# A change to a kernel

A Trainium2 kernel in Tile. Each change is traced through the code before it is run; then its result is given, and at the end why.

## The inputs

From the reference program:

~~~python
D_MODEL = 1024
BATCH = 1
SEQ = 1024
DEPTH = 2
D_MIX = D_MODEL
DN_HEADS = 4
DN_HEAD_DIM = 128
DN_WIDTH = DN_HEADS * DN_HEAD_DIM
DN_CONV = 4
CHUNK = 64
SC_WIDTH = D_MIX - DN_WIDTH
SC_GROUPS = 4
SC_GROUP_DIM = SC_WIDTH // SC_GROUPS
SC_CONV = 3
D_FF = ((8 * D_MODEL + 3 * 256 - 1) // (3 * 256)) * 256
W_IN_COLS = 4 * DN_WIDTH + 2 * DN_HEADS + 3 * SC_WIDTH
EPS = 1e-6
kernel_name = 'hybrid_gdn_shortconv_swiglu'
_drawn_inputs = setup_inputs
def setup_inputs(seed: int = 0) -> dict:
    key = jax.random.key(seed)
    ks = jax.random.split(key, 16)
    f32 = jnp.float32
    def nrm(k, shape, scale):
        return jax.random.normal(k, shape, f32) * scale
    def gain(k, shape):
        return 1.0 + 0.02 * jax.random.normal(k, shape, f32)
    x = nrm(ks[0], (BATCH, SEQ, D_MODEL), 1.0)
    norm1_g = gain(ks[1], (DEPTH, D_MODEL))
    w_in = nrm(ks[2], (DEPTH, D_MODEL, W_IN_COLS), D_MODEL ** -0.5)
    dn_conv_w = nrm(ks[3], (DEPTH, DN_CONV, 3 * DN_WIDTH), DN_CONV ** -0.5)
    dn_a_log = jnp.log(jax.random.uniform(ks[4], (DEPTH, DN_HEADS), f32, 1.0, 16.0))
    dt = jnp.exp(jax.random.uniform(ks[5], (DEPTH, DN_HEADS), f32, math.log(1e-3), math.log(1e-1)))
    dn_dt_bias = dt + jnp.log(-jnp.expm1(-dt))
    dn_norm_g = gain(ks[6], (DEPTH, DN_HEAD_DIM))
    sc_conv_w = nrm(ks[7], (DEPTH, SC_CONV, SC_WIDTH), SC_CONV ** -0.5)
    sc_norm_g = gain(ks[8], (DEPTH, SC_WIDTH))
    w_out = nrm(ks[9], (DEPTH, D_MIX, D_MODEL), D_MIX ** -0.5)
    norm2_g = gain(ks[10], (DEPTH, D_MODEL))
    ffn_w_gate = nrm(ks[11], (DEPTH, D_MODEL, D_FF), D_MODEL ** -0.5)
    ffn_w_up = nrm(ks[12], (DEPTH, D_MODEL, D_FF), D_MODEL ** -0.5)
    ffn_w_down = nrm(ks[13], (DEPTH, D_FF, D_MODEL), D_FF ** -0.5)
    final_norm_g = gain(ks[14], (D_MODEL,))
    return {'x': x, 'norm1_g': norm1_g, 'w_in': w_in, 'dn_conv_w': dn_conv_w,
            'dn_a_log': dn_a_log, 'dn_dt_bias': dn_dt_bias, 'dn_norm_g': dn_norm_g,
            'sc_conv_w': sc_conv_w, 'sc_norm_g': sc_norm_g, 'w_out': w_out,
            'norm2_g': norm2_g, 'ffn_w_gate': ffn_w_gate, 'ffn_w_up': ffn_w_up,
            'ffn_w_down': ffn_w_down, 'final_norm_g': final_norm_g}
def setup_inputs(seed=0):
    import zlib
    import numpy as np
    out = dict(_drawn_inputs(seed))
    spreads = {}
    factors = {'dn_norm_g': 5.197, 'sc_norm_g': 3.296, 'norm2_g': 3.07, 'final_norm_g': 2.871}
    for name, (base, spread) in spreads.items():
        noise = np.random.default_rng([zlib.crc32(name.encode()), seed]).standard_normal(out[name].shape)
        drawn = base * np.exp(spread * noise) if base else spread * noise
        out[name] = __import__('jax').numpy.asarray(drawn.astype(out[name].dtype))
    for name, factor in factors.items():
        out[name] = (out[name] * factor).astype(out[name].dtype)
    return out
~~~

## The kernel

This version passes the check below. Parts that the changes do not touch are left out, as marked.

~~~python
from contextlib import ExitStack
import concourse.bass as bass
import concourse.tile as tile
from concourse import mybir
from concourse.masks import make_identity
from concourse._compat import with_exitstack
F32 = mybir.dt.float32
F32R = mybir.dt.float32r
I32 = mybir.dt.int32
AF = mybir.ActivationFunctionType
ALU = mybir.AluOpType
AX = mybir.AxisListType
PSUM = bass.MemoryType.PSUM
DRAM = bass.MemoryType.DRAM
P = 128
T = 1024
D = 1024
KD = D // P
HALF = 512
NH = 4
NC = T // P
DFF = 2816
NF = DFF // P
EPS = 1e-6
BASE = 32
LAG, TOK_LAG, SC_LAG, INV_LAG, GATE_LAG = 6, 36, 30, 110, 10
NHB = 32
QORD = ("P1", "P6", "P5", "P2", "P7", "P3", "P4")
ADDS = {"P1": (0,), "P6": (), "P5": (1, 3), "P2": (0,), "P7": (2, 3), "P3": (1,), "P4": (2,)}
BANKS = ("ch0", "ch1", "o0", "o1", "mm", "mm", "aux", "fx")
BT = {"P1": [("h", "h")] * 4, "P2": [("h", "h")] * 4, "P6": [("h", "h")] * 4, "P5": [("h", "h")] * 4,
      "P7": [("k", "q")] * 4, "P3": [("kdec", "v2")] * 4, "P4": [("U", "Y"), ("U", "Y"), ("row", "A"), ("row", "A")]}
BT2 = {"P1": [("h", "h")] * 3, "P5": [("h", "h")] * 3, "P2": [("h", "h")] * 3, "P6": [("h", "h")] * 3,
       "P7": [("k", "q")] * 3, "P3": [("kdec", "v2")] * 3, "P4": [("k", "q"), ("kdec", "v2"), ("h", "h")]}
STG = ("pre", "h", "pre", "h", "pre", "h")
GJ = 3
NG = 3
def dram_ap(t, offset, dims):
    a = t[:]
    return bass.AP(a.tensor, a.offset + offset, dims)
@with_exitstack
def tile_hybrid(ctx, tc, x, norm1_g, w_in, dn_conv_w, dn_a_log, dn_dt_bias, dn_norm_g,
# ... lines 43 to 45 left out
    V, S, G, PE = nc.vector, nc.scalar, nc.gpsimd, nc.tensor
    dma = nc.sync.dma_start
    DEPTH = norm1_g.shape[0]
    const = ctx.enter_context(tc.tile_pool(name="const", bufs=1))
    ring = ctx.enter_context(tc.tile_pool(name="ring", bufs=4))
    hpool = ctx.enter_context(tc.tile_pool(name="hpool", bufs=NHB))
    wp = ctx.enter_context(tc.tile_pool(name="wp", bufs=1))
    prep_ = ctx.enter_context(tc.tile_pool(name="prep", bufs=3))
    sm = ctx.enter_context(tc.tile_pool(name="sm", bufs=2))
    pp = ctx.enter_context(tc.tile_pool(name="pp", bufs=1, space=PSUM))
    SB = {"y": 2, "z": 4, "k": 4, "q": 4, "row": 2, "eta": 1, "sqp": 1, "kdec": 4, "v2": 4, "U": 4, "A": 4,
          "Y": 4, "ub": 1, "yb": 1, "tb": 1, "X": 1, "R": 2, "rr0": 1, "rr1": 1, "vn0": 1, "vn1": 1, "St": 6}
    PS = {"mm": 2, "fx": 1, "aux": 1, "ch0": 1, "ch1": 1, "o0": 1, "o1": 1}
    def sb(tag, name, shape=(P, HALF), dt=F32):
        if tag == "h":
            return hpool.tile([P, HALF], dt, tag=tag, name=name)
        if tag == "pre":
            t = prep_.tile([P, 16 + HALF], dt, tag=tag, name=name)
            return t[0:shape[0], 0:shape[-1]] if len(shape) == 2 else t[:, 0:HALF].rearrange("p (c i) -> p c i", i=shape[-1])
        return wp.tile(list(shape), dt, tag=tag, bufs=SB[tag], name=name)
    def ps_(tag, name, shape=(P, HALF)):
        return pp.tile(list(shape), F32, tag=tag, bufs=PS[tag], name=name)
    dram = ctx.enter_context(tc.tile_pool(name="dram", bufs=1, space=DRAM))
    ident = const.tile([P, P], F32, name="ident")
    make_identity(nc, ident)
    ones1 = const.tile([P, 1], F32, name="ones1")
    G.memset(ones1, 1.0)
    tri = const.tile([P, P], F32, name="tri")
    G.memset(tri, 1.0)
    G.affine_select(out=tri, in_=tri, compare_op=ALU.is_ge, fill=0.0, base=0,
                    pattern=[[1, P]], channel_multiplier=-1)
    n_st1 = DEPTH * (8 + 8 + 48)
    n_st2 = DEPTH * (1 + 12 + 4) + KD
    cst1 = const.tile([P, n_st1], F32, name="cst1")
    cst2 = const.tile([P, n_st2], F32, name="cst2")
    alog = const.tile([P, DEPTH, NH], F32, name="alog")
    dtb = const.tile([P, DEPTH, NH], F32, name="dtb")
    def c_norm1(l, k):
        return cst1[:, l * 8 + k:l * 8 + k + 1]
    def c_norm2(l, k):
        o = DEPTH * 8 + l * 8 + k
        return cst1[:, o:o + 1]
    def c_conv(l, j, c):
        o = DEPTH * 16 + l * 48 + j * 12 + c
        return cst1[:, o:o + 1]
    def c_og(l, k):
        o = l if k < 4 else DEPTH * 13 + l * 4 + (k - 4)
        return cst2[:, o:o + 1]
    def c_sconv(l, j, g):
        o = DEPTH + l * 12 + j * 4 + g
        return cst2[:, o:o + 1]
    xd = dram.tile([P, KD, T], F32, name="xd")
    od = [[dram.tile([P, HALF], F32, name=f"od{k}_{h}") for h in range(2)] for k in range(KD)]
    gd = dram.tile([32, P], F32, name="gd")
    USZ = 129 * 128
    ud = [dram.tile([4 * 129, 128], F32, name=f"ud{i}") for i in range(NH)]
    yd = [dram.tile([4 * 129, 128], F32, name=f"yd{i}") for i in range(NH)]
    wd = [dram.tile([4 * 129, 128], F32, name=f"wd{i}") for i in range(NH)]
    rd = dram.tile([32, P], F32, name="rd")
    hsd = [{q: dram.tile([P, HALF], F32, name=f"hs{p}_{q}") for q in (QORD if p < NG * GJ else QORD[:1] + QORD[3:4] + QORD[5:])}
           for p in range(NF // 2)]
    NB = P // BASE
    def full_ap(t):
        return dram_ap(t, 0, [[128, 128], [USZ, 4], [1, 128]])
    def diag_ap(t):
        return dram_ap(t, 0, [[USZ // NB, 4 * NB], [128, BASE], [1, BASE]])
    def rsqrt(xin, shape, name, stream):
        y = sm.tile(shape, F32, tag=f"rs_y_{stream}", bufs=2, name=f"y_{name}")
        t = sm.tile(shape, F32, tag=f"rs_t_{stream}", bufs=1, name=f"t_{name}")
        h = sm.tile(shape, F32, tag=f"rs_h_{stream}", bufs=1, name=f"h_{name}")
# ... lines 116 to 125 left out
        V.scalar_tensor_tensor(y, t, 1.5 * c, y, ALU.add, ALU.mult)
        return y
    def split_w(view, name, kd=KD, w=P, eng=None, tags=None):
        raw = ring.tile([P, kd, w], F32, tag="raw", bufs=3, name=f"raw_{name}")
        dma(raw, view)
        return split_raw(raw, name, eng, tags)
    def split_raw(raw, name, eng=None, tags=None):
        if tags:
            hi, lo = [sb(t, f"{p}_{name}", list(raw.shape), F32R) for t, p in zip(tags, ("hi", "lo"))]
        else:
            hi = ring.tile(list(raw.shape), F32R, tag="whi", bufs=3, name=f"hi_{name}")
            lo = ring.tile(list(raw.shape), F32R, tag="wlo", bufs=3, name=f"lo_{name}")
        S.copy(hi, raw)
        (eng or V).tensor_tensor(lo, raw, hi.bitcast(F32), ALU.subtract)
        return hi, lo
    last_mm = [None]
    def mm3(ps, w, m, n, tick=None):
        for k in range(n):
            for i, j in ((0, 0), (0, 1), (1, 0)):
                last_mm[0] = PE.matmul(ps, lhsT=w(k)[i], rhs=m(k)[j], start=k + i + j == 0, stop=k + i == n).ins
                if tick:
                    tick()
    def hpair(name, k):
        return [hpool.tile([P, HALF], F32R, tag="h", name=f"h{p}_{name}_{k}") for p in ("hi", "lo")]
    def row_r(ssq, name, stream="n"):
        m = sm.tile([P, 4], F32, tag="rr", bufs=2, name=f"rr_{name}")
        V.tensor_scalar(m, ssq, 1.0 / D, EPS, ALU.mult, ALU.add)
        y = sm.tile([P, 4], F32, tag="rowr", bufs=4, name=f"rowr_{name}")
        V.tensor_copy(y, rsqrt(m, [P, 4], name, stream))
        return y
    def make_h(xs, r, gain, bc, name):
        for c in range(4):
            PE.matmul(bc[:, c * P:(c + 1) * P], lhsT=r[:, c:c + 1].broadcast_to([P, P]), rhs=ident,
                      start=True, stop=True)
        res = []
        for k in range(KD):
            hi, lo = hpair(name, k)
            t = sb("z", f"ht_{name}_{k}")
            V.scalar_tensor_tensor(t, xs(k), gain(k), bc, ALU.mult, ALU.mult)
            S.copy(hi, t)
            (G if k % 2 else V).tensor_tensor(lo, t, hi.bitcast(F32), ALU.subtract)
            res.append((hi, lo))
        return res
    def wsl(w):
        return lambda k: (w[0][:, k, :], w[1][:, k, :])
    XT0 = ["U"] * 4 + ["row", "eta", "row", "sqp"]
    XT1 = ["Y"] * 4 + ["A"] * 4
    pre_w = {}
    def w_in_tile(l, c0, name, w=P):
        key = (l, name)
        if key not in pre_w:
            pre_w[key] = split_w(w_in[l][:, c0:c0 + w].rearrange("(k p) c -> p k c", p=P), name, w=w)
        return pre_w.pop(key)
    def w_in_early(l):
        raw = sm.tile([P, KD, 8], F32, tag="ba_raw", bufs=1, name=f"raw_ba{l}")
        dma(raw, w_in[l][:, 2048:2056].rearrange("(k p) c -> p k c", p=P))
        raws = []
        for c0, name, eng in ((512, f"k{l}_0", G), (0, f"q{l}_0", G), (1024, f"v{l}_0", G)):
            t = ring.tile([P, KD, P], F32, tag="raw", bufs=3, name=f"raw_{name}")
            dma(t, w_in[l][:, c0:c0 + P].rearrange("(k p) c -> p k c", p=P))
            raws.append((t, name, eng))
        def split():
            both = sm.tile([P, KD, 16], F32R, tag="w_ba", bufs=1, name=f"w_ba{l}")
            S.copy(both[:, :, 0:8], raw)
            G.tensor_tensor(both[:, :, 8:16], raw, both[:, :, 0:8].bitcast(F32), ALU.subtract)
            pre_w[l, "ba"] = both
            for t, name, eng in raws:
                pre_w[l, name] = split_raw(t, name, eng)
        return split
    st1 = sb("rr0", "st1", (n_st1, P))
    st2 = sb("rr1", "st2", (n_st2, P))
    xts = []
    for c in range(4):
        xt = sb(("ub", "yb")[c], f"xt_{c}", (P, D)) if c < 2 else \
            ring.tile([P, D], F32, tag=("whi", "wlo")[c - 2], bufs=3, name=f"xt_{c}")
        dma(xt, x[0, c * P:(c + 1) * P, :])
        xts.append(xt)
    split_early = w_in_early(0)
    dma(st1[0:DEPTH * 8, :], norm1_g.rearrange("l (k p) -> (l k) p", p=P))
# ... lines 205 to 217 left out
    XTB = ("ch0", "ch1", "o0", "o1")
    xT = [[sb(XT0[k], f"xT0_{k}") for k in range(KD)], [sb(XT1[k], f"xT1_{k}") for k in range(KD)]]
    ss = sm.tile([P, 4], F32, tag="ss0", name="ss0")
    s2x = sm.tile([P, 4, 2], F32, tag="ss1", bufs=1, name="ss1_0")
    for c, xt in enumerate(xts):
        for kk in range(2):
            sq = sb("v2", f"sq0_{c}_{kk}")
            S.activation(sq, xt[:, kk * HALF:(kk + 1) * HALF], AF.Square, accum_out=s2x[:, c, kk:kk + 1])
        for kk in range(2):
# ... lines 227 to 242 left out
    def x_half1():
        s2x = sm.tile([P, 4, 2], F32, tag="ss1", bufs=1, name="ss1_1")
        for c in range(4):
            for kk in range(2):
                sq = sb("v2", f"sq1_{c}_{kk}")
                S.activation(sq, xp[c][kk], AF.Square, accum_out=s2x[:, c, kk:kk + 1])
                ps = ps_(XTB[(c * 2 + kk) % 4], f"xtp1_{c}_{kk}", (P, 4, P))
# ... lines 250 to 253 left out
        ss = sm.tile([P, 4], F32, tag="ss0", name="ss0_1")
# ... lines 255 to 261 left out
    S.activation(alog, alog, AF.Exp)
    zero = sb("kdec", "zero", (P, 4, P))
    G.memset(zero, 0.0)
    for t in yd + wd:
        dma(full_ap(t), zero)
    for l in range(DEPTH):
        if True:
            w_l = w_in[l]
            hs = [h0, h1]
            sh4 = [P, 4, P]
            def aux(name, shape=(P, HALF)):
                return ps_("aux", name, shape)
            def fx(name, shape=(P, HALF)):
                return ps_("fx", name, shape)
            def bank(tag):
                return lambda name, shape: ps_(tag, name, shape)
            def wcols(c0, n=P):
                return w_l[:, c0:c0 + n].rearrange("(k p) c -> p k c", p=P)
            beta = sm.tile([P, NC, NH], F32, tag="beta", name=f"beta{l}", bufs=1)
            gcum = sm.tile([P, NC, NH], F32, tag="gcum", name=f"gcum{l}", bufs=1)
            neta = sm.tile([P, NC, NH], F32, tag="neta", name=f"neta{l}", bufs=1)
            ngl = sm.tile([P, NC, NH], F32, tag="ngl", name=f"ngl{l}", bufs=1)
            def ba():
# ... lines 285 to 296 left out
                tph = sm.tile([P, NC, 8], F32, tag="ba_tph", bufs=1, name=f"ba_tph{nm}")
                tp = sm.tile([P, NC, 8], F32, tag="ba_tp", bufs=1, name=f"ba_tps{nm}")
# ... lines 299 to 301 left out
                def st(tag):
                    return sm.tile(sh, F32, tag=f"ba_{tag}", bufs=1, name=f"{tag}{nm}")
# ... lines 304 to 328 left out
                grow = sm.tile([32, P], F32, tag="grow", bufs=1, name=f"grow{nm}")
# ... lines 330 to 335 left out
            def spawn(gen, lag=0):
                jobs.append([lag, gen])
            def move(job):
                with tc.issue_after(last_mm[0]):
                    try:
                        job[0] = next(job[1])
                    except StopIteration:
                        jobs.remove(job)
            def tick():
                for job in list(jobs):
                    job[0] -= 1
                    if job[0] <= 0:
                        move(job)
            def drain():
                while jobs:
                    move(min(jobs, key=lambda j: j[0]))
            def proj(w, half, name):
                ps = ps_("mm", f"ps_{name}")
                mm3(ps, wsl(w), lambda k: hs[half][k], KD, tick)
                return ps
            halos = {}
            def halo_of(key):
                if key not in halos:
                    halos[key] = sm.tile([P, 3], F32, tag=f"halo{key}", bufs=1, name=f"halo{key}_{l}")
                return halos[key]
# ... lines 361 to 379 left out
            def kvq(hd, half, ty):
                c0, ch = {"k": (512, 4), "q": (0, 0), "v": (1024, 8)}[ty]
                if (hd, ty) not in kvq_w:
                    kvq_w[hd, ty] = w_in_tile(l, c0 + hd * P, f"{ty}{l}_{hd}")
                nm = f"{ty}{l}_{hd}_{half}"
                ps = proj(kvq_w[hd, ty], half, nm)
                dst = sb({"v": "z"}.get(ty, ty), f"{ty}T_{nm}")
                conv_silu(ps, ch + hd, f"c{ty}{hd}", half, dst, nm)
                units.setdefault((hd, half), {})[ty] = dst
            def sumsq(ps, dst, nm):
                sq = sb("sqp", f"sq{nm}", sh4)
                for c in range(4):
                    S.activation(sq[:, c, :], ps[:, c, :], AF.Square, accum_out=dst[:, c:c + 1])
            def transposed(src, nm, bank):
                t = bank(nm, sh4)
                for c in range(4):
                    PE.transpose(t[:, c, :], src[:, c * P:(c + 1) * P], ident)
                return t
            def s8(tag, nm, bufs=2, n=8):
                return sm.tile([P, n], F32, tag=f"d_{tag}", bufs=bufs, name=f"{tag}_{nm}")
            def key_tok(hd, half):
                nm = f"{l}_{hd}_{half}"
                u, ss = units[hd, half], stat(hd)["ss"]
                ktok = transposed(u["k"], f"ktok_{nm}", aux)
                u["kdec"] = sb("kdec", f"kdec_{nm}", sh4)
                S.copy(u["kdec"], ktok)
                sumsq(ktok, ss[:, half * 4:half * 4 + 4], f"k_{nm}")
            def query_tok(hd, half):
                nm = f"{l}_{hd}_{half}"
                qtok = transposed(units[hd, half]["q"], f"qtok_{nm}", fx)
                sumsq(qtok, stat(hd)["ss"][:, 8 + half * 4:12 + half * 4], f"q_{nm}")
            stats_of = {}
            def stat(hd):
                if hd not in stats_of:
                    nm = f"{l}_{hd}"
                    stats_of[hd] = {"ss": s8("ss", nm, 2, 16), "gl": s8("gl", nm, 3)}
                return stats_of[hd]
# ... lines 417 to 434 left out
                row = sb("row", f"row_{nm}", sh4)
                dma(row, dram_ap(gd, (half * 16 + hd) * P, [[0, P], [NH * P, 4], [1, P]]))
                eta = sb("eta", f"eta_{nm}", sh4)
# ... lines 438 to 447 left out
            def gram(hd, half, slot):
# ... lines 449 to 453 left out
                U = sb("U", f"U_{nm}", sh4)
                A = sb("A", f"A_{nm}", sh4)
# ... lines 456 to 464 left out
                V.tensor_tensor(u["kdec"], u["kdec"], u["kd"].unsqueeze(2).broadcast_to(sh4), ALU.mult)
                u.update(U=U, A=A)
            def value_tok(hd, half):
                nm = f"{l}_{hd}_{half}"
                u = units[hd, half]
                h4 = slice(half * 4, half * 4 + 4)
                vtok = transposed(u["v"], f"vtok_{nm}", aux)
                v2 = sb("v2", f"v2_{nm}", sh4)
                V.scalar_tensor_tensor(v2, vtok, 0.5, u["irk"][:, h4].unsqueeze(2).broadcast_to(sh4),
                                       ALU.mult, ALU.mult)
                u["v2"] = v2
            def invert(g):
                B = BASE
                np_ = 4 * 4 * NB
                ub = sb("ub", f"ub_{l}_{g}", (np_, B, B))
                yb = sb("yb", f"yb_{l}_{g}", (np_, B, B))
                tb = sb("tb", f"tb_{l}_{g}", (np_, B * B // 4))
# ... lines 482 to 497 left out
            def merge(hd, half, slot):
                nm = f"{l}_{hd}_{half}"
                U = units[hd, half]["U"]
                Y = sb("Y", f"Y_{nm}", sh4)
                X = sb("X", f"X_{nm}", (P, 4, 64))
# ... lines 503 to 510 left out
                R = sb("R", f"R32_{nm}", (P, 4, 32))
# ... lines 512 to 528 left out
                R = sb("R", f"R64_{nm}", (P, 4, 64))
# ... lines 530 to 540 left out
                def chp(hd, n, c):
                    return ps_(f"ch{hd % 2}", f"{n}_{l}_{hd}_{half}_{c}", (P, P))
# ... lines 543 to 555 left out
                        V.scalar_tensor_tensor(rr[hd], cp, neta[:, half * 4 + c, hd:hd + 1], u["v2"][:, c, :],
                                               ALU.mult, ALU.add)
# ... lines 558 to 571 left out
                            Sn = sb("St", f"S_{l}_{hd}_{half}_{c}", (P, P))
# ... lines 573 to 591 left out
                    on = sb("v2", f"on_{nm}_{i}", sh4)
# ... lines 593 to 598 left out
            def zproj(hd, half, w):
                nm = f"z{l}_{hd}_{half}"
                ps = proj(w, half, nm)
                th = sb("pre", f"th_{nm}")
                S.activation(th, ps, AF.Tanh, scale=0.5)
                z = sb("z", f"z_{nm}")
                V.scalar_tensor_tensor(z, th, 1.0, ps, ALU.add, ALU.mult)
                units[hd, half]["z"] = z
                gate(hd, half)
            def gate(hd, half):
                u = units[hd, half]
                if "on" not in u or "z" not in u or "gated" in u:
                    return
                u["gated"] = True
                z = u["z"]
                ot = transposed(u["on"].rearrange("p c i -> p (c i)"), f"ot_{l}_{hd}_{half}", aux)
                V.tensor_tensor(z, ot.rearrange("p c i -> p (c i)"), z, ALU.mult)
                dma(od[hd][half][:], z)
            sc_m = sm.tile([P, 4, NC], F32, tag="s_m", bufs=1, name=f"m_sc{l}")
# ... lines 618 to 638 left out
                    def stats_job(y=y, half=half, nm=nm):
                        sumsq(transposed(y, f"sp_{nm}", fx), sc_m[:, g, half * 4:half * 4 + 4], f"_{nm}")
                        yield from ()
                    spawn(stats_job(), SC_LAG)
            def sc_norm():
                nm = f"sc{l}"
                m = sc_m.rearrange("p g c -> p (g c)")
                V.tensor_scalar(m, m, 1.0 / P, EPS, ALU.mult, ALU.add)
                r = rsqrt(m, [P, 32], f"r_{nm}", "s")
                rp = fx(f"rt_{nm}", (32, HALF))
                PE.transpose(rp[:, :P], r, ident)
                rrow = sm.tile([32, P], F32, tag="grow", bufs=1, name=f"rrow_{nm}")
                V.tensor_copy(rrow, rp[:, :P])
                dma(rd[:], rrow)
            def call(fn, *args):
                fn(*args)
                yield from ()
            def head(hd, group):
                order = [(ty, half) for half in range(2) for ty in "kqv"] if hd == 0 else \
                    [(ty, half) for ty in "kqv" for half in range(2)]
                for ty, half in order:
# ... lines 660 to 671 left out
                def finish():
                    head_stats(hd)
                    yield 12
                    for half in range(2):
                        gram(hd, half, (hd % 2) * 2 + half)
                        value_tok(hd, half)
                        yield 24
                    if group is not None:
                        spawn(group, 0)
                spawn(finish(), TOK_LAG)
            def group(g):
                yield 12
                invert(g)
                yield INV_LAG
                for half in range(2):
                    for hd in (2 * g, 2 * g + 1):
                        yield from merge(hd, half, (hd % 2) * 2 + half)
                    yield LAG
                    yield from chain(g, half)
# ... lines 691 to 701 left out
            spawn(call(sc_norm), SC_LAG + 12)
            w = [split_w(wcols(1536 + hd * P), f"z{l}_{hd}") for hd in (2, 3)]
            for half in range(2):
                for i in range(2):
                    zproj(2 + i, half, w[i])
            drain()
        if True:
            last_layer = l + 1 == DEPTH
            def accum_sq(acc, src, d, name):
                if d == 0:
                    S.activation(acc[0], src, AF.Square)
                    return
                sq = sb("z", f"sq_{name}")
                S.activation(sq, src, AF.Square)
                if d + 1 < KD:
                    V.tensor_tensor(acc[0], acc[0], sq, ALU.add)
                else:
                    acc.append(sq)
            def psx(name, shape=(P, HALF)):
                return ps_("fx", name, shape)
            def stats(acc, name):
                sp = psx(f"sp_{name}")
                for c in range(4):
                    for i in range(2):
                        PE.matmul(sp[:, c:c + 1], lhsT=acc[i][:, c * P:(c + 1) * P], rhs=ones1, start=i == 0, stop=i == 1)
                return row_r(sp[:, 0:4], name)
            def split(src, tags, name, eng=V):
                res = []
                for tag, p in zip(tags, ("hi", "lo")):
                    nm = f"{p}_{name}"
                    res.append(hpool.tile([P, HALF], F32R, tag="h", name=nm) if tag == "h"
                               else sb(tag, nm, (P, HALF), F32R))
                S.copy(res[0], src)
                eng.tensor_tensor(res[1], src, res[0].bitcast(F32), ALU.subtract)
                return res
            B = {q: [] for q in QORD}
            cnt = [0, 0, 0]
            class Weights:
                def __init__(self, view, nj, name):
                    self.view, self.nj, self.name = view, nj, name
                    self.m, self.w = [], {}
                    self.load(0)
                    self.split(self.m[0], 2, ("P1", "P2"))
                def load(self, i):
                    self.m.append(ring.tile([P, 2 * self.nj, P], F32, tag="raw", bufs=3, name=f"m{i}_{self.name}"))
                    dma(self.m[i], self.view(i))
                def split(self, src, n, qs):
                    hi = ring.tile([P, n * self.nj, P], F32R, tag="whi", bufs=3, name=f"hi{qs[0]}_{self.name}")
                    lo = ring.tile([P, n * self.nj, P], F32R, tag="wlo", bufs=3, name=f"lo{qs[0]}_{self.name}")
                    S.copy(hi, src)
                    V.tensor_tensor(lo, src, hi.bitcast(F32), ALU.subtract)
                    for i, q in enumerate(qs):
                        self.w[q] = lambda j, i=i: (hi[:, n * j + i, :], lo[:, n * j + i, :])
                def rest(self):
                    for _ in self.parts():
                        pass
                    return self
                def parts(self):
                    self.load(1)
                    m = self.m
                    s = sb(("yb", "ub")[cnt[0] % 2], f"s_{self.name}", (P, 2 * self.nj, P))
                    cnt[0] += 1
                    a11, a12 = [m[0].rearrange("p (j s) c -> p s j c", s=2)[:, i] for i in range(2)]
                    a21, a22 = [m[1].rearrange("p (j s) c -> p s j c", s=2)[:, i] for i in range(2)]
                    s1, s2 = [s.rearrange("p (j s) c -> p s j c", s=2)[:, i] for i in range(2)]
                    G.tensor_tensor(s1, a21, a22, ALU.add)
                    G.tensor_tensor(s2, s1, a11, ALU.subtract)
                    self.split(s, 2, ("P5", "P6"))
                    G.tensor_tensor(a21, a11, a21, ALU.subtract)
                    yield
                    self.split(m[1], 2, ("P7", "P4"))
                    yield
                    G.tensor_tensor(a11, a12, s2, ALU.subtract)
                    self.split(a11, 1, ("P3",))
                    yield
            def prod(q, w, ops, nj, name):
                ps = ps_(BANKS[cnt[1] % 8], f"{q}_{name}")
                cnt[1] += 1
                mm3(ps, w.w[q], lambda j: ops[q][j], nj)
                return ps
            def gu_view(w, p):
                return lambda i: w[l][:, (2 * p + i) * P:(2 * p + i + 1) * P].rearrange("(k p) c -> p k c", p=P)
            SGT = ("U", "U", "eta", "sqp")
            HDT = ("Y", "Y", "A", "A")
            class GateUp:
                def __init__(self, p, up, sg):
                    self.nm = f"{'u' if up else 'g'}{l}_{p}"
                    self.p, self.up, self.sg = p, up, sg
                    self.w = Weights(gu_view(ffn_w_up if up else ffn_w_gate, p), 4, self.nm)
                    self.ps, self.res, self.u2, self.u4 = {}, [None] * 4, None, None
                def step(self, q):
                    ps, nm = self.ps, self.nm
                    ps[q] = prod(q, self.w, B, 4, nm)
                    if q == "P1":
                        self.p1 = sb("z", f"p1_{nm}")
                        S.copy(self.p1, ps["P1"])
                    if q == "P2":
                        self.out(0, "P2", self.p1)
                    if self.u2 is None and "P6" in ps:
                        self.u2 = sb("y", f"u2_{nm}")
                        V.tensor_tensor(self.u2, ps["P6"], self.p1, ALU.add)
                    if self.u4 is None and self.u2 is not None and "P5" in ps:
                        self.u4 = sb("z", f"u4_{nm}")
                        V.tensor_tensor(self.u4, ps["P5"], self.u2, ALU.add)
                    if self.u4 is not None:
                        if "P7" in ps and self.res[3] is None:
                            self.out(3, "P7", self.u4)
                            V.tensor_tensor(self.u2, ps["P7"], self.u2, ALU.add)
                        if "P3" in ps and self.res[1] is None:
                            self.out(1, "P3", self.u4)
                        if "P4" in ps and self.res[2] is None:
                            self.out(2, "P4", self.u2)
                def out(self, o, q, u):
                    t = sb((HDT if self.up else SGT)[o], f"c{o}_{self.nm}")
                    self.res[o] = t
                    V.tensor_tensor(t, self.ps[q], u, ALU.add)
                    if self.up:
                        V.tensor_tensor(t, t, self.sg[o], ALU.mult)
                    else:
                        S.activation(t, t, AF.Silu)
            mats = []
            def mat(i):
                return GateUp(i // 2, i % 2, mats[i - 1].res if i % 2 else None)
            korder = [0, 1, 4, 5, 6, 7, 2, 3]
            os_ = [[], []]
            for half in range(2):
                nm = f"{l}_{half}"
                for i, k in enumerate(korder):
# ... lines 830 to 832 left out
                    if k >= 4:
                        rb = sb("kdec", f"rb_{nm}_{k}")
                        dma(rb, dram_ap(rd, ((k - 4) * NC + half * 4) * P, [[0, P], [1, HALF]]))
                        V.tensor_tensor(ot, ot, rb, ALU.mult)
                    S.activation(oh, ot, AF.Copy, scale=c_og(l, k))
                    V.scalar_tensor_tensor(ol, ot, c_og(l, k), oh.bitcast(F32), ALU.mult, ALU.subtract)
                    os_[half].append((oh, ol))
            hT = [None, None]
            wos = []
            def next_wo():
                n = len(wos)
                if n < 2 * KD:
                    d = n % KD
                    wos.append(split_w(w_out[l][:, d * P:(d + 1) * P].rearrange("(k p) c -> p k c", p=P), f"o{l}_{n}"))
            next_wo()
            next_wo()
            for half in range(2):
                nm = f"{l}_{half}"
                xh = [sb((XT0, XT1)[half][k], f"xh{nm}_{k}") for k in range(KD)]
                hT[half] = xh
                acc = [sb("pre", f"acc2_{nm}")]
                for d in range(KD):
# ... lines 855 to 859 left out
                    xs_ = xd[:, d, half * HALF:(half + 1) * HALF]
                    dma(xo, xs_)
                    V.tensor_tensor(xh[d], ps, xo, ALU.add)
                    accum_sq(acc, xh[d], d, f"2_{nm}_{d}")
                    dma(xs_, xh[d])
                    if half * KD + d == 2 * KD - 2:
                        mats.append(mat(0))
                        mats.append(mat(1))
                        p0, p1 = [m.w.parts() for m in mats]
                        for it in (p0, p0, p1, p0, p1, p1):
                            next(it)
                r = stats(acc, f"n2_{nm}")
                bc = psx(f"bc_{nm}")
                for c in range(4):
                    PE.matmul(bc[:, c * P:(c + 1) * P], lhsT=r[:, c:c + 1].broadcast_to([P, P]), rhs=ident,
                              start=True, stop=True)
                def scaled(k):
                    V.scalar_tensor_tensor(xh[k], xh[k], c_norm2(l, k), bc, ALU.mult, ALU.mult)
                if half == 0:
                    for k in (0, 2, 4, 6, 1, 3, 5, 7):
                        scaled(k)
                        q = "P2" if k % 2 else "P1"
                        B[q].append(split(xh[k], BT[q][k // 2], f"h{q}_{l}_{k}", G))
                else:
                    x0, x1 = hT
                    def opnd(q, j, src, eng=V):
                        B[q].append(split(src, BT[q][j], f"h{q}_{l}_{j}", eng))
                    t2s = []
                    for j in range(4):
                        scaled(2 * j)
                        V.tensor_tensor(x0[2 * j], x1[2 * j], x0[2 * j], ALU.subtract)
                        opnd("P5", j, x0[2 * j], G)
                    for j in range(4):
                        scaled(2 * j + 1)
                        t2 = sb(("pre", "y")[j % 2], f"t2_{l}_{j}")
                        V.tensor_tensor(t2, x1[2 * j + 1], x0[2 * j], ALU.subtract)
                        t2s.append(t2)
                        opnd("P6", j, t2)
                    for j in range(4):
                        V.tensor_tensor(x1[2 * j], x1[2 * j + 1], x1[2 * j], ALU.subtract)
                        opnd("P7", j, x1[2 * j])
            def last_opnds(q):
                for j in range(4):
                    if q == "P4":
                        G.tensor_tensor(hT[0][2 * j + 1], hT[0][2 * j + 1], t2s[j], ALU.subtract)
                    B[q].append(split(hT[0 if q == "P4" else 1][2 * j + 1], BT[q][j], f"h{q}_{l}_{j}", V))
            last_opnds("P3")
            def spill(p, hid):
                b11, b12, b21, b22 = hid
                st = {"P1": b11, "P2": b21, "P3": b22}
                if p < NG * GJ:
                    st["P5"], st["P6"], st["P7"], st["P4"] = [sb(SGT[i], f"t{i}_{l}_{p}") for i in range(4)]
                    G.tensor_tensor(st["P5"], b12, b11, ALU.subtract)
                    G.tensor_tensor(st["P6"], b22, st["P5"], ALU.subtract)
                    G.tensor_tensor(st["P7"], b22, b12, ALU.subtract)
                    G.tensor_tensor(st["P4"], b21, st["P6"], ALU.subtract)
                else:
                    st["P4"] = b12
                for q, t in st.items():
                    dma(hsd[p][q][:], t)
            stage_n = [0]
            def staged(src, name):
                t = sb(STG[stage_n[0] % len(STG)], name)
                stage_n[0] += 1
                dma(t, src[:])
                return t
            def bprep(g, q, ops):
                ops[q] = []
                for j in range(GJ):
                    t = staged(hsd[g * GJ + j][q], f"st{q}_{l}_{g}_{j}")
                    ops[q].append(split(t, BT2[q][j], f"d{q}_{l}_{g}_{j}", G if j == 2 else V))
            NP = NF // 2
            Bd = {}
            for i in range(2 * NP):
                if i == 0:
                    for qs in (("P1", "P2"), ("P5",), ("P6",), ("P7",), ("P3",), ("P4",)):
                        if qs[0] in ("P4",):
                            last_opnds(qs[0])
                        for m in mats[:2]:
                            for q in qs:
                                m.step(q)
                elif i > 1:
                    for q in QORD:
                        mats[i].step(q)
                        if i + 1 == 2 * NP:
                            bprep(0, q, Bd)
                if i + 2 < 2 * NP:
                    mats.append(mat(i + 2))
                    mats[-1].w.rest()
                if i % 2:
                    spill(i // 2, mats[i].res)
            xT = [[None] * KD, [None] * KD]
            def load_x(dp):
                for d in (2 * dp, 2 * dp + 1):
                    for half in range(2):
                        xT[half][d] = sb((XT0, XT1)[half][d], f"xT{l}_{half}_{d}")
                        dma(xT[half][d], xd[:, d, half * HALF:(half + 1) * HALF])
            def xs(k, half, xT=xT):
                return xT[half][k]
            def dn_view(g, dp):
                rows = slice(g * GJ * 2 * P, (g + 1) * GJ * 2 * P)
                return lambda i: ffn_w_down[l][rows, (2 * dp + i) * P:(2 * dp + i + 1) * P].rearrange(
                    "(k p) c -> p k c", p=P)
            u2 = [None] * 4
            def dn_w(n):
                return Weights(dn_view(n // 4, n % 4), GJ, f"d{l}_{n // 4}_{n % 4}").rest()
            ws = [dn_w(0), dn_w(1)]
            load_x(0)
            nxt = {}
            for g in range(NG):
                for dp in range(4):
                    n = g * 4 + dp
                    nm = f"d{l}_{g}_{dp}"
                    if n + 2 < NG * 4:
                        ws.append(dn_w(n + 2))
                    if n < 3:
                        load_x(n + 1)
                    for q in QORD:
                        ps = prod(q, ws[n], Bd, GJ, nm)
                        if q == "P1" and g == 0:
                            u2[dp] = sb("z", f"u2_{nm}")
                            S.copy(u2[dp], ps)
                        elif q in ("P1", "P6"):
                            V.tensor_tensor(u2[dp], u2[dp], ps, ALU.add)
                        for o in ADDS[q]:
# ... lines 985 to 994 left out
            def end(half, acc):
                nonlocal h0, h1
                r = stats(acc[half], f"n1_{l + 1}_{half}")
                if not last_layer:
                    for k in range(KD):
                        dma(xd[:, k, half * HALF:(half + 1) * HALF], xs(k, half))
                    if half == 0:
                        w_in_early(l + 1)()
                    h = make_h(lambda k: xs(k, half), r, lambda k: c_norm1(l + 1, k),
                               psx(f"bc1_{l + 1}_{half}"), f"n1_{l + 1}_{half}")
                    if half == 0:
                        h0 = h
                    else:
                        h1 = h
                    return
                for c in range(4):
                    ts_ = slice(half * HALF + c * P, half * HALF + (c + 1) * P)
                    tl = slice(c * P, (c + 1) * P)
                    xt = ring.tile([P, D], F32, tag="raw", bufs=3, name=f"xo_{half}_{c}")
                    for kk in range(2):
                        ps = ps_(("ch0", "ch1", "o0", "o1")[(c * 2 + kk) % 4], f"fp_{half}_{c}_{kk}", (P, 4, P))
                        for k in range(4):
                            PE.transpose(ps[:, k, :], xg[half][kk * 4 + k][:, tl], ident)
                        xo, pf = xt[:, kk * HALF:(kk + 1) * HALF], ps.rearrange("p k i -> p (k i)")
                        if kk:
                            S.activation(xo, pf, AF.Copy, scale=r[:, c:c + 1])
                        else:
                            V.tensor_scalar(xo, pf, r[:, c:c + 1], None, ALU.mult)
                    dma(out[0, ts_, :], xt)
            tail = list(range(NG * GJ * 2, NF))
            hid = {}
            for half in range(2):
                for m in tail:
                    t = staged(hsd[m // 2][("P1", "P2", "P4", "P3")[half * 2 + m % 2]], f"ft{l}_{half}_{m}")
                    hid[half, m] = split(t, (("k", "q"), ("kdec", "v2"))[m % 2] if half else ("h", "h"), f"f{l}_{half}_{m}", G if m % 2 else V)
            wdn = [split_w(ffn_w_down[l][m * P:(m + 1) * P, :].rearrange("p (k c) -> p k c", c=P), f"d{l}_{m}",
                           tags=None if m > tail[0] else ("ub", "yb")) for m in tail]
            acc = [[sb("pre", f"acc1_{l}_{h}")] for h in range(2)]
            xg = [[], []]
            for half in range(2):
                for d in range(KD):
                    ps = ps_(("mm", "mm", "aux", "ch0", "ch1", "o0", "o1")[cnt[2] % 7], f"pd{l}_{d}_{half}")
                    cnt[2] += 1
                    mm3(ps, lambda i: (wdn[i][0][:, d, :], wdn[i][1][:, d, :]), lambda i: hid[half, tail[i]], len(tail))
                    V.tensor_tensor(xs(d, half), ps, xs(d, half), ALU.add)
                    accum_sq(acc[half], xs(d, half), d, f"1_{l}_{half}_{d}")
                    if last_layer:
                        t = hpool.tile([P, HALF], F32, tag="h", name=f"xg_{half}_{d}")
                        S.activation(t, xs(d, half), AF.Copy, scale=cst2[:, DEPTH * 17 + d:DEPTH * 17 + d + 1])
                        xg[half].append(t)
                end(half, acc)
_INS = ['x', 'norm1_g', 'w_in', 'dn_conv_w', 'dn_a_log', 'dn_dt_bias', 'dn_norm_g', 'sc_conv_w',
        'sc_norm_g', 'w_out', 'norm2_g', 'ffn_w_gate', 'ffn_w_up', 'ffn_w_down', 'final_norm_g']
_OUTS = [((1, 1024, 1024), 'float32')]
def kernel(**inputs):
    import numpy as _np
    import concourse.bacc as _bacc
    import concourse.tile as _tile
    from concourse import mybir as _mybir
    from concourse.bass_utils import run_bass_kernel_spmd as _run
    nc = _bacc.Bacc("TRN2", target_bir_lowering=False, num_devices=1)
    arrays, args = {}, []
    for name in _INS:
        a = _np.ascontiguousarray(inputs[name])
        arrays[f"in_{name}_dram"] = a
        args.append(nc.dram_tensor(f"in_{name}_dram", a.shape, _mybir.dt.from_np(a.dtype), kind="ExternalInput").ap())
    for i, (shape, dtype) in enumerate(_OUTS):
        dt = _mybir.dt.from_np(_np.dtype(dtype))
        args.append(nc.dram_tensor(f"out_{i}_dram", shape, dt, kind="ExternalOutput").ap())
    with _tile.TileContext(nc) as tc:
        tile_hybrid(tc, *args)
    r = _run(nc, [arrays], core_ids=[0])
# ... lines 1067 to 1069 left out
~~~

## The check

Each version is built for the chip and then run in the instruction-level simulator with its race detector on. The run must end, and the outputs must be finite and agree with the reference within bounds. A version can fail by a data race, a semaphore race, a deadlock, NaN or inf, wrong values, a read of memory that it has not written, or a refusal by the build. The simulator fills memory that was never written with NaN and refuses most reads of bytes that still belong to an earlier tile. Tile gives a tile its slot at its first write; tiles of one tag take their slots in the order in which the code first writes them, while other ready work may be reordered; a deadlock over slots is found when the kernel is built. The race detector takes semaphore waits and drains, with what follows from them, as order. Queue order serves between TensorE's matmuls and transposes, except in the row-tile case below; on another engine it does not order a compute instruction's write after an earlier compute instruction's read, whatever the distance. It also counts as data races, when nothing orders them, two engines on one PSUM bank and 32-partition quadrant, reads included; two matmuls from different row tiles of one tiling mode into one bank and quadrant; and two Pool instructions in which different Q7 cores both read or both write the same 16 partitions, the cores being counted from each operand's start partition. A wait on an engine's compute instruction covers its earlier compute instructions. Most reads of SBUF or PSUM bytes last written under another tensor's name are refused, padding included.

## Change 1, to the kernel above

~~~diff
--- before.py
+++ after.py
@@ -54,7 +54,9 @@
     sm = ctx.enter_context(tc.tile_pool(name="sm", bufs=2))
     pp = ctx.enter_context(tc.tile_pool(name="pp", bufs=1, space=PSUM))
     SB = {"y": 2, "z": 4, "k": 4, "q": 4, "row": 2, "eta": 1, "sqp": 1, "kdec": 4, "v2": 4, "U": 4, "A": 4,
-          "Y": 4, "ub": 1, "yb": 1, "tb": 1, "X": 1, "R": 2, "rr0": 1, "rr1": 1, "vn0": 1, "vn1": 1, "St": 6}
+          "Y": 4, "ub": 1, "yb": 1, "rr0": 1, "rr1": 1}
+    PB = {"tb": 1, "X": 1, "R": 2, "vn0": 1, "vn1": 1, "St": 6}
+    phase = [None]
     PS = {"mm": 2, "fx": 1, "aux": 1, "ch0": 1, "ch1": 1, "o0": 1, "o1": 1}
     def sb(tag, name, shape=(P, HALF), dt=F32):
         if tag == "h":
@@ -62,7 +64,11 @@
         if tag == "pre":
             t = prep_.tile([P, 16 + HALF], dt, tag=tag, name=name)
             return t[0:shape[0], 0:shape[-1]] if len(shape) == 2 else t[:, 0:HALF].rearrange("p (c i) -> p c i", i=shape[-1])
+        if tag in PB:
+            return phase[0].tile(list(shape), dt, tag=tag, bufs=PB[tag], name=name)
         return wp.tile(list(shape), dt, tag=tag, bufs=SB[tag], name=name)
+    def pad_phase():
+        G.memset(phase[0].tile([P, 24], F32, tag="pad", name="pad"), 0.0)
     def ps_(tag, name, shape=(P, HALF)):
         return pp.tile(list(shape), F32, tag=tag, bufs=PS[tag], name=name)
     dram = ctx.enter_context(tc.tile_pool(name="dram", bufs=1, space=DRAM))
@@ -129,12 +135,19 @@
         raw = ring.tile([P, kd, w], F32, tag="raw", bufs=3, name=f"raw_{name}")
         dma(raw, view)
         return split_raw(raw, name, eng, tags)
+    turn = [None]
+    def w_pair(shape, name):
+        if turn[0] is not None:
+            turn[0] = (turn[0] + 1) % 4
+            if turn[0] == 3:
+                ts = [phase[0].tile([P, D], F32R, tag=f"w{p}4", bufs=1, name=f"{p}_{name}") for p in ("hi", "lo")]
+                return [t[:, :shape[1] * shape[2]].rearrange("p (k c) -> p k c", c=shape[2]) for t in ts]
+        return [ring.tile(shape, F32R, tag=f"w{p}", bufs=3, name=f"{p}_{name}") for p in ("hi", "lo")]
     def split_raw(raw, name, eng=None, tags=None):
         if tags:
             hi, lo = [sb(t, f"{p}_{name}", list(raw.shape), F32R) for t, p in zip(tags, ("hi", "lo"))]
         else:
-            hi = ring.tile(list(raw.shape), F32R, tag="whi", bufs=3, name=f"hi_{name}")
-            lo = ring.tile(list(raw.shape), F32R, tag="wlo", bufs=3, name=f"lo_{name}")
+            hi, lo = w_pair(list(raw.shape), name)
         S.copy(hi, raw)
         (eng or V).tensor_tensor(lo, raw, hi.bitcast(F32), ALU.subtract)
         return hi, lo
@@ -168,7 +181,7 @@
         return res
     def wsl(w):
         return lambda k: (w[0][:, k, :], w[1][:, k, :])
-    XT0 = ["U"] * 4 + ["row", "eta", "row", "sqp"]
+    XT0 = ["U", "row", "U", "eta", "U", "row", "U", "sqp"]
     XT1 = ["Y"] * 4 + ["A"] * 4
     pre_w = {}
     def w_in_tile(l, c0, name, w=P):
@@ -265,7 +278,7 @@
     for t in yd + wd:
         dma(full_ap(t), zero)
     for l in range(DEPTH):
-        if True:
+        with tc.tile_pool(name=f"mixer{l}", bufs=1, side="right") as phase[0]:
             w_l = w_in[l]
             hs = [h0, h1]
             sh4 = [P, 4, P]
@@ -705,8 +718,10 @@
                 for i in range(2):
                     zproj(2 + i, half, w[i])
             drain()
-        if True:
+            pad_phase()
+        with tc.tile_pool(name=f"ffn{l}", bufs=1, side="right") as phase[0]:
             last_layer = l + 1 == DEPTH
+            turn[0] = 3
             def accum_sq(acc, src, d, name):
                 if d == 0:
                     S.activation(acc[0], src, AF.Square)
@@ -742,12 +757,15 @@
                     self.m, self.w = [], {}
                     self.load(0)
                     self.split(self.m[0], 2, ("P1", "P2"))
+                def again(self):
+                    self.m = []
+                    self.load(0)
+                    return self
                 def load(self, i):
                     self.m.append(ring.tile([P, 2 * self.nj, P], F32, tag="raw", bufs=3, name=f"m{i}_{self.name}"))
                     dma(self.m[i], self.view(i))
                 def split(self, src, n, qs):
-                    hi = ring.tile([P, n * self.nj, P], F32R, tag="whi", bufs=3, name=f"hi{qs[0]}_{self.name}")
-                    lo = ring.tile([P, n * self.nj, P], F32R, tag="wlo", bufs=3, name=f"lo{qs[0]}_{self.name}")
+                    hi, lo = w_pair([P, n * self.nj, P], f"{qs[0]}_{self.name}")
                     S.copy(hi, src)
                     V.tensor_tensor(lo, src, hi.bitcast(F32), ALU.subtract)
                     for i, q in enumerate(qs):
@@ -863,9 +881,9 @@
                     accum_sq(acc, xh[d], d, f"2_{nm}_{d}")
                     dma(xs_, xh[d])
                     if half * KD + d == 2 * KD - 2:
-                        mats.append(mat(0))
-                        mats.append(mat(1))
-                        p0, p1 = [m.w.parts() for m in mats]
+                        for i in range(4):
+                            mats.append(mat(i))
+                        p0, p1 = [m.w.parts() for m in mats[:2]]
                         for it in (p0, p0, p1, p0, p1, p1):
                             next(it)
                 r = stats(acc, f"n2_{nm}")
@@ -882,13 +900,13 @@
                         B[q].append(split(xh[k], BT[q][k // 2], f"h{q}_{l}_{k}", G))
                 else:
                     x0, x1 = hT
-                    def opnd(q, j, src, eng=V):
-                        B[q].append(split(src, BT[q][j], f"h{q}_{l}_{j}", eng))
+                    def opnd(q, j, src):
+                        B[q].append(split(src, BT[q][j], f"h{q}_{l}_{j}"))
                     t2s = []
                     for j in range(4):
                         scaled(2 * j)
                         V.tensor_tensor(x0[2 * j], x1[2 * j], x0[2 * j], ALU.subtract)
-                        opnd("P5", j, x0[2 * j], G)
+                        opnd("P5", j, x0[2 * j])
                     for j in range(4):
                         scaled(2 * j + 1)
                         t2 = sb(("pre", "y")[j % 2], f"t2_{l}_{j}")
@@ -901,8 +919,8 @@
             def last_opnds(q):
                 for j in range(4):
                     if q == "P4":
-                        G.tensor_tensor(hT[0][2 * j + 1], hT[0][2 * j + 1], t2s[j], ALU.subtract)
-                    B[q].append(split(hT[0 if q == "P4" else 1][2 * j + 1], BT[q][j], f"h{q}_{l}_{j}", V))
+                        V.tensor_tensor(hT[0][2 * j + 1], hT[0][2 * j + 1], t2s[j], ALU.subtract)
+                    B[q].append(split(hT[0 if q == "P4" else 1][2 * j + 1], BT[q][j], f"h{q}_{l}_{j}"))
             last_opnds("P3")
             def spill(p, hid):
                 b11, b12, b21, b22 = hid
@@ -927,25 +945,29 @@
                 ops[q] = []
                 for j in range(GJ):
                     t = staged(hsd[g * GJ + j][q], f"st{q}_{l}_{g}_{j}")
-                    ops[q].append(split(t, BT2[q][j], f"d{q}_{l}_{g}_{j}", G if j == 2 else V))
+                    ops[q].append(split(t, BT2[q][j], f"d{q}_{l}_{g}_{j}"))
             NP = NF // 2
             Bd = {}
             for i in range(2 * NP):
                 if i == 0:
-                    for qs in (("P1", "P2"), ("P5",), ("P6",), ("P7",), ("P3",), ("P4",)):
-                        if qs[0] in ("P4",):
-                            last_opnds(qs[0])
+                    for m in mats:
+                        m.step("P1")
+                        m.step("P2")
+                    for q in ("P5", "P6", "P7", "P3", "P4"):
+                        if q == "P4":
+                            last_opnds(q)
                         for m in mats[:2]:
-                            for q in qs:
-                                m.step(q)
+                            m.step(q)
                 elif i > 1:
                     for q in QORD:
-                        mats[i].step(q)
+                        if i > 3 or q not in ("P1", "P2"):
+                            mats[i].step(q)
                         if i + 1 == 2 * NP:
                             bprep(0, q, Bd)
                 if i + 2 < 2 * NP:
-                    mats.append(mat(i + 2))
-                    mats[-1].w.rest()
+                    if i > 1:
+                        mats.append(mat(i + 2))
+                    (mats[i + 2].w if i > 1 else mats[i + 2].w.again()).rest()
                 if i % 2:
                     spill(i // 2, mats[i].res)
             xT = [[None] * KD, [None] * KD]
@@ -999,6 +1021,7 @@
                     for k in range(KD):
                         dma(xd[:, k, half * HALF:(half + 1) * HALF], xs(k, half))
                     if half == 0:
+                        turn[0] = None
                         w_in_early(l + 1)()
                     h = make_h(lambda k: xs(k, half), r, lambda k: c_norm1(l + 1, k),
                                psx(f"bc1_{l + 1}_{half}"), f"n1_{l + 1}_{half}")
@@ -1026,7 +1049,7 @@
             for half in range(2):
                 for m in tail:
                     t = staged(hsd[m // 2][("P1", "P2", "P4", "P3")[half * 2 + m % 2]], f"ft{l}_{half}_{m}")
-                    hid[half, m] = split(t, (("k", "q"), ("kdec", "v2"))[m % 2] if half else ("h", "h"), f"f{l}_{half}_{m}", G if m % 2 else V)
+                    hid[half, m] = split(t, (("k", "q"), ("kdec", "v2"))[m % 2] if half else ("h", "h"), f"f{l}_{half}_{m}")
             wdn = [split_w(ffn_w_down[l][m * P:(m + 1) * P, :].rearrange("p (k c) -> p k c", c=P), f"d{l}_{m}",
                            tags=None if m > tail[0] else ("ub", "yb")) for m in tail]
             acc = [[sb("pre", f"acc1_{l}_{h}")] for h in range(2)]
@@ -1043,6 +1066,7 @@
                         S.activation(t, xs(d, half), AF.Copy, scale=cst2[:, DEPTH * 17 + d:DEPTH * 17 + d + 1])
                         xg[half].append(t)
                 end(half, acc)
+            pad_phase()
 _INS = ['x', 'norm1_g', 'w_in', 'dn_conv_w', 'dn_a_log', 'dn_dt_bias', 'dn_norm_g', 'sc_conv_w',
         'sc_norm_g', 'w_out', 'norm2_g', 'ffn_w_gate', 'ffn_w_up', 'ffn_w_down', 'final_norm_g']
 _OUTS = [((1, 1024, 1024), 'float32')]
~~~

### Trace

1. Hunks in order.
- `SB` loses tb, X, R, vn0, vn1, St. `PB` holds them, and `sb` takes them from `phase[0]`. `pad_phase` memsets a [P, 24] tile.
- `w_pair`: every fourth hi/lo pair goes to phase tags whi4/wlo4 (bufs 1), the others to ring whi/wlo (bufs 3).
- `XT0` becomes U,row,U,eta,U,row,U,sqp.
- The mixer and ffn bodies become right-side pool scopes; `turn[0] = 3` at ffn entry.
- `again` resets `self.m` and reloads m[0]. `Weights.split` uses `w_pair`.
- Four mats are created at `half * KD + d` = 14, which is d=6 of half 1. P1/P2 of all four run first at i == 0.
- Several subtractions move from Pool to VectorE.
- `turn[0] = None` before `w_in_early(l + 1)()`. `pad_phase()` closes both scopes.

2. Pool scopes. Is a PB tag written while `phase[0]` is None? The printed users are invert (tb), merge (X, R) and chain (St), all inside the mixer. The printed early tiles use rr0, rr1, ub, yb, v2, kdec and the tags of `XT0` and `XT1`. Lines 205 to 217 are left out. In ffn no printed call names a PB tag.

3. Space. St is 6 x 512 B, tb 1 KiB, X 1 KiB, R 2 x 1 KiB, which is 7 KiB plus vn0 and vn1. The ffn phase holds 4 + 4 KiB. With vn0 and vn1 at 512 B each, the mixer phase is also 8 KiB. Their shapes are left out, as are many `sm` tiles, so no total can be formed. If they are so, growth is the 96 B pad and its rounding.

4. Lifetime of w_pair tiles. Does a phase tile outlive its pool? The weights for the next mixer come from `w_in_early(l + 1)()`, after `turn[0] = None`, so they lie in the ring. `wdn` is created earlier and read only inside the ffn scope. Layer 1's mixer runs with turn None; ffn sets 3 again. Slices: 8*128 = 1024 = D, and P3's pair takes 1*4*128 = 512 columns. P5/P6 with GJ=3 take 768. All fit. Each slice is fully written by the copy and the subtraction before any matmul. Closed.

5. Turn counts at `half * KD + d` = 14. The w_out pairs n=0..15 have turns 0,1,2,3,..., so pair 15 is in whi4/wlo4. The `next_wo` call in the loop is left out. Then mat0, mat1, mat2 take ring slots and mat3 takes whi4. Mat3's first write waits for the d=15 product, which comes later in the code. That product needs only pair 15, a bank and the `os_` operands, and other ready work may pass a blocked write. No cycle.

6. Raw slots (3). m0 of g0 and u0 stay live for `parts`. m0 of g1 frees after its P1/P2 split, and u1's m0 takes that slot, then g0's m1 takes it. u0's m1 waits for g0's m1, which is released by the second `next(p0)`. That split needs a ring pair, free after a P1/P2 product, whose operands were made in half 0. Later `again()` loads a fresh m[0] from the same view, so a11 and a12 read real data. Closed.

7. Ring pairs. After the twelve P tables: g0 P56 waits for g0 P1/P2; g0 P74 for u0 P1/P2; u0 P56 for g1 P1/P2; g0 P3 in whi4 for u1 P1/P2. u0 P74 takes the slot of g0 P56. u0 P3 takes u0 P56's slot once u0 P6 is done, since slots come from the free set. g1 P56 follows after u0 P3. No wait on P4 is forced.

8. z (4 slots). `self.p1` of all four mats is live together: four. Does g0's u4 find a slot? At P6, `V.tensor_tensor(self.u2, ps["P6"], self.p1, ALU.add)` is g0's last p1 read, before u4's write. So z becomes u0p1, g1p1, u1p1, g0u4, then u0u4 replaces u0p1. At i=2 and i=3 g1 and u1 do likewise. Closed. u2 uses y, held by t2s[1] and t2s[3] until the in-place P4 subtractions, which take no slot.

9. PSUM. Eight P1/P2 products use ch0, ch1, o0, o1, mm, mm, aux, fx. The last, in fx, waits for half 1's `bc`. The scaling that releases `bc` needs none of the later banks. P2 evacuations wait for U or Y slots, which free after the t2s, P7 and P3 operands. Those use pre, y, h, k, q, kdec, v2: no cycle.

10. U (4). First writes: g0 res0, g1 res0, g0 res1, P4 hi0, hi1. Each gate result dies at the matching up multiply: g0 res0 and g1 res0 in the P2 steps, g0 res1 in u0's P3 step. The four even x0 tiles die after t2s. Enough.

11. Y (4). First writes: u0 res0, u1 res0, u0 res1, P4 lo0, P4 lo1. That is five, where the old order had four before spill(0). Is it a cycle? lo1 waits for a release. u0 res0 (b11) has two further readers in `spill(0)`: `G.tensor_tensor(st["P5"], b12, b11, ALU.subtract)` and the P1 DMA. b12 is u0 res1, from P3, not P4. The P5 tile takes a U slot after hi0 and hi1, with g0 res1's slot free. Neither reader needs B["P4"], so both may be scheduled past the blocked lo1 write and release b11. The DMA target `hsd[0]["P1"]` is independent. The cycle does not close, provided ready spill work is taken while lo1 is blocked. Afterwards Y holds lo0, lo1, u1 res0, u1 res1: four, with u0 res1 freed by spill's P7.

12. Can anything else hold b12 or b11? b12 needs P3 and u4. u4 needs u2 in y, released by the P4 subtraction on t2s[1], which precedes lo1's write. x0[3] in eta stays until lo1; only g0 res2 and spill's P7 tile want eta, and neither feeds b11. Row: hi2 takes x0[1]'s slot after j=0, hi3 takes x0[5]'s after j=2. A: u0 res3, lo2, lo3, u0 res2 make four. sqp: g0 res3 waits for x0[7], read last at j=3, which needs only row and A slots. Closed.

13. `load_x` with the new XT0: row tiles hi2 and hi3 die at the last P4 product, as do hi0 and hi1 in U; the last gate results in U and eta/sqp die at the up multiplies. All six tags hold one layer's x. x in half 0 uses four U, two row, one eta, one sqp, as before. Closed.

14. Values. P1 and P2 of mats 2 and 3 run once: at i > 1 the test `i > 3 or q not in ("P1", "P2")` skips them for 2 and 3. u1's out(0) multiplies by g1's res[0], which is set by g1's P2 step just before it. `mat(3)` sees `mats[2].res`, the same list. Pool-to-VectorE moves keep the arithmetic; SBUF operands are legal on both.

15. Weighing. The riskiest place is Y's fifth tile; the line that opens it is `G.tensor_tensor(st["P5"], b12, b11, ALU.subtract)`, independent of P4. Next are space, with a small growth on an unseen total, and the left-out lines. No printed line yields a certain fault. The forecast is a pass, with a deadlock over slots as the main alternative.

Verdict before the run: it passes the check (chance of passing: 70 in 100).

### Result

The version passed the check.

## Why change 1 passed

A near version deadlocked:

~~~text
DeadlockException: Deadlock detected!
Tile m1_u0_0_5373 (needed by I-5374, InstDMACopy from kernel.py::766) is waiting for a slot of tag 'raw' of pool 'ring' (bufs=3); all of that tag's slots are held by m0_g0_0_5339, m0_u0_0_5345, m1_g0_0_5363.
Tile hi_hP4_0_2_5812 (needed by I-5814, InstTensorCopy from kernel.py::749) is waiting for a slot of tag 'row' of pool 'wp' (bufs=2); all of that tag's slots are held by xh0_0_1_4692, xh0_0_5_4696.
[cut]
~~~

From that version to this one:

~~~diff
--- before.py
+++ after.py
@@ -884,6 +884,6 @@
                         for i in range(4):
                             mats.append(mat(i))
-                        parts = [m.w.parts() for m in mats[:2]]
-                        for it in parts:
+                        p0, p1 = [m.w.parts() for m in mats[:2]]
+                        for it in (p0, p0, p1, p0, p1, p1):
                             next(it)
                 r = stats(acc, f"n2_{nm}")
@@ -955,7 +955,4 @@
                         m.step("P2")
                     for q in ("P5", "P6", "P7", "P3", "P4"):
-                        if q in ("P7", "P3"):
-                            for it in parts:
-                                next(it)
                         if q == "P4":
                             last_opnds(q)
~~~

The place closest to breaking is the interleaving of the split generators for the first gate and up matrices. Now `raw` has three slots, and at that point they hold m0 of g0, m0 of u0 and, after u1's m0 leaves, m1 of g0. The up matrix's `self.load(1)` needs one of these slots. The first to come free is m1 of g0, after `self.split(m[1], 2, ("P7", "P4"))`.

`for it in (p0, p0, p1, p0, p1, p1):` puts that split, the second step of p0, before p1's first step. Its ring pair waits for the early P1/P2 products, whose operands come from half 0.

The near version advanced each generator once. In code order the ring pairs were then g0 P5/P6, u0 P5/P6, g0 P7/P4. Tiles of one tag are first written in code order, so g0's P7/P4 pair had to follow u0's P5/P6 pair. That pair needs m1 of u0, which needs the slot of m1 of g0, which only g0's P7/P4 split releases first. The message prints the raw end: `m1_u0_0_5373` waits while `m0_g0`, `m0_u0` and `m1_g0` hold the tag.

The `row` entry, `hi_hP4_0_2` behind x0[1] and x0[5], is likely downstream. The order rule comes from the stated Tile behaviour, the holders from the message. The cycle is found at build time, so no program reaches a chip.

The trace in hindsight. The forecast was right. Step 6 decided it: "released by the second `next(p0)`", together with step 7's order, g0 P74 before u0 P56. Neither step states that code order within the ring tags makes this necessary, and step 15 ranked Y's fifth tile as riskiest, which the printed part of the near version's message does not show.

One count is false. Step 7 says "After the twelve P tables"; four P1/P2 pairs precede, eight hi/lo tiles, one pair of them in whi4/wlo4. Step 12 also names the wrong slot: g0's u2 takes the `y` slot of t2s[1], and it is read until g0's P4 step, so u0's u2, on which b12 rests, needs the slot of t2s[3]. The subtraction that reads t2s[3] comes at j=3, after lo1's write in the code; it works in place, needs no slot and may pass the blocked write, so the step's conclusion stands.

Step 3 rested on a guess for vn0 and vn1 and on unseen tiles; step 5 on the left-out `next_wo` call. The pass settles that space suffices and that Y's fifth tile (u0 res0, u1 res0, u0 res1, lo0, lo1) closes no cycle.

To carry over. When generators that load and split weights are interleaved over shared ring tags, write out the first writes of each tag in code order, and check that the split releasing a raw slot comes before any split that needs the next load.
